# A change to a kernel

A Trainium2 kernel in raw Bass. Each change is traced through the code before it is run; then its result is given, and at the end why.

## The inputs

From the reference program:

~~~python
D_MODEL = 1024
BATCH = 1
SEQ = 256
DEPTH = 2
N_META = 16
D_MIX = D_MODEL
POOL_WIDTH = D_MIX // 4
POOL_WINDOWS = (2, 4, 8, 16)
POOL_GROUP = POOL_WIDTH // len(POOL_WINDOWS)
CONV_WIDTH = D_MIX // 4
CONV_K = 3
GLA_WIDTH = D_MIX // 2
GLA_HEADS = 4
GLA_DV = GLA_WIDTH // GLA_HEADS
GLA_DK = GLA_DV // 2
GLA_KW = GLA_HEADS * GLA_DK
GLA_GATE_RANK = 16
GLA_TAU = 16.0
GLA_CHUNK = 64
D_FF = 2816
FFN_RESID = 0.5
EPS = 1e-6
PROJ_SIZES = (POOL_WIDTH, CONV_WIDTH, CONV_WIDTH, CONV_WIDTH, GLA_KW, GLA_KW, GLA_WIDTH, GLA_GATE_RANK, GLA_WIDTH)
D_PROJ = sum(PROJ_SIZES)
kernel_name = 'hymba_pool_conv_gla_macaron_block'
_drawn_inputs = setup_inputs
def setup_inputs(seed: int = 0) -> dict:
    key = jax.random.key(seed)
    ks = jax.random.split(key, 22)
    f32 = jnp.float32
    nrm = lambda k, shape, s: jax.random.normal(k, shape, f32) * s
    gain = lambda k, shape: 1.0 + 0.02 * jax.random.normal(k, shape, f32)
    return {
        'x': nrm(ks[0], (BATCH, SEQ, D_MODEL), 1.0),
        'meta': nrm(ks[1], (N_META, D_MODEL), 1.0),
        'ffn1_pre': gain(ks[2], (DEPTH, D_MODEL)),
        'ffn1_post': gain(ks[3], (DEPTH, D_MODEL)),
        'ffn1_wg': nrm(ks[4], (DEPTH, D_MODEL, D_FF), D_MODEL ** -0.5),
        'ffn1_wu': nrm(ks[5], (DEPTH, D_MODEL, D_FF), D_MODEL ** -0.5),
        'ffn1_wd': nrm(ks[6], (DEPTH, D_FF, D_MODEL), D_FF ** -0.5),
        'mix_pre': gain(ks[7], (DEPTH, D_MODEL)),
        'mix_post': gain(ks[8], (DEPTH, D_MODEL)),
        'w_in': nrm(ks[9], (DEPTH, D_MODEL, D_PROJ), D_MODEL ** -0.5),
        'pool_w': nrm(ks[10], (DEPTH, len(POOL_WINDOWS), POOL_GROUP, POOL_GROUP), POOL_GROUP ** -0.5),
        'pool_scale': gain(ks[11], (DEPTH, POOL_WIDTH)),
        'conv_w': nrm(ks[12], (DEPTH, CONV_K, CONV_WIDTH), CONV_K ** -0.5),
        'gla_w2': nrm(ks[13], (DEPTH, GLA_GATE_RANK, GLA_KW), GLA_GATE_RANK ** -0.5),
        'gla_b2': nrm(ks[14], (DEPTH, GLA_KW), 0.01),
        'gla_norm': gain(ks[15], (DEPTH, GLA_WIDTH)),
        'w_out': nrm(ks[16], (DEPTH, D_MIX, D_MODEL), D_MIX ** -0.5),
        'ffn2_pre': gain(ks[17], (DEPTH, D_MODEL)),
        'ffn2_post': gain(ks[18], (DEPTH, D_MODEL)),
        'ffn2_wg': nrm(ks[19], (DEPTH, D_MODEL, D_FF), D_MODEL ** -0.5),
        'ffn2_wu': nrm(ks[20], (DEPTH, D_MODEL, D_FF), D_MODEL ** -0.5),
        'ffn2_wd': nrm(ks[21], (DEPTH, D_FF, D_MODEL), D_FF ** -0.5),
    }
def setup_inputs(seed=0):
    import zlib
    import numpy as np
    out = dict(_drawn_inputs(seed))
    spreads = {}
    factors = {'ffn1_post': 3.232,
     'mix_post': 2.691,
     'pool_scale': 12.181,
     'gla_b2': 8.0,
     'gla_norm': 13.593,
     'ffn2_pre': 4.072,
     'ffn2_post': 16.417}
    for name, (base, spread) in spreads.items():
        noise = np.random.default_rng([zlib.crc32(name.encode()), seed]).standard_normal(out[name].shape)
        drawn = base * np.exp(spread * noise) if base else spread * noise
        out[name] = __import__('jax').numpy.asarray(drawn.astype(out[name].dtype))
    for name, factor in factors.items():
        out[name] = (out[name] * factor).astype(out[name].dtype)
    return out
~~~

## The kernel

This version passes the check below. Parts that the changes do not touch are left out, as marked.

~~~python
from contextlib import ExitStack
import numpy as np
import concourse.bass as bass
from concourse import mybir
ALU = mybir.AluOpType
ACT = mybir.ActivationFunctionType
F32 = mybir.dt.float32
F32R = mybir.dt.float32r
I32 = mybir.dt.int32
U32 = mybir.dt.uint32
P = 128
NMETA = 16
# ... lines 13 to 17 left out
HEADS = 4
# ... lines 19 to 29 left out
PROJ = (("v0", 1536), ("v1", 1792), ("pool", 0), ("cb", 256), ("cc", 512), ("cu", 768), ("g0", 2064), ("g1", 2320))
OUT = {name: n + 1 for n, name in enumerate(("q", "k", "pool", "cb", "cc", "cu", "g0", "g1"))}
# ... lines 32 to 38 left out
def shape_constants(T):
# ... lines 40 to 42 left out
    for g, w in enumerate(POOL_WINDOWS):
        at = P + (g // 2) * T
        c[(g % 2) * 64:(g % 2) * 64 + 64, at:at + T] = 1.0 / np.minimum(t + 1, w)
    s, t = np.arange(P)[:, None] % 32, np.arange(32)[None, :]
    at = P + 2 * T
    c[:, at:at + 32] = (s // BASE == t // BASE) & (s <= t)
    for n, bs in enumerate(LEVELS):
        at += 32
        c[:, at:at + 32] = (s // bs == t // bs) & (s % bs < bs // 2) & (t % bs >= bs // 2)
    return c
def trunk(nc, x, meta, ffn1_pre, ffn1_post, ffn1_wg, ffn1_wu, ffn1_wd, mix_pre, mix_post, w_in,
# ... lines 54 to 56 left out
    T = SEQ + NMETA
    DEPTH = w_in.shape[0]
# ... lines 59 to 62 left out
    for layer in range(DEPTH):
        for kind in ("ffn1", "mix", "ffn2"):
            last = layer == DEPTH - 1
            phases.append(dict(
                kind=kind, layer=layer, u0=u0, b=len(phases),
                f=2 * layer + (kind == "ffn2"),
                m=layer,
                t_in=NMETA if last and kind == "ffn2" else 0,
                t_out=NMETA if last and kind != "ffn1" else 0))
            u0 += MIX_UNITS if kind == "mix" else FFN_UNITS
    NB = len(phases)
    def weights(ph):
        wg, wu, wd = (ffn1_wg, ffn1_wu, ffn1_wd) if ph["kind"] == "ffn1" else (ffn2_wg, ffn2_wu, ffn2_wd)
# ... lines 76 to 78 left out
    with ctx:
        def sb(name, shape, dt=F32):
            return ctx.enter_context(nc.sbuf_tensor(name, shape, dt))
        def sem(name):
            return ctx.enter_context(nc.semaphore(name))
# ... lines 84 to 94 left out
        w_glow = sb("w_glow", [P, DEPTH * KT, NMETA])
        ones = sb("ones", [P, T])
        par = sb("par", [P, P])
        r_pre = sb("r_pre", [P, T])
        eps = sb("eps", [P, 1])
        tables = sb("tables", [P, 32])
        w2 = sb("w2", [NMETA, DEPTH, 256])
# ... lines 102 to 107 stand in the diff
        stats = mean4[:, 0:24].rearrange("p (t n) -> p t n", t=2)
        moments, last_ms, last_rms, last_inv = (mean4[:, 24 + 4 * i:28 + 4 * i].rearrange("p (t n) -> p t n", t=2)
                                                for i in range(4))
        def mask(n, rows, cols):
            at = P + 2 * T + n * 32
            return cst[0:rows, at:at + cols].bitcast(U32)
        ffn_floats = 2 * FT * T + 8 * T
        PAD = 16
        mix_floats = (6 * 2 + 4 * 4 + 2 * HEADS + 4 + 2 + 8) * T + 1536 + 8 * 32 + 4 * TAIL + 2 * (2 + T) + 2 * T // BASE
# ... lines 117 to 139 left out
        la = place("la", [P, 2, T])
# ... lines 141 to 143 left out
        kd = place("kd", [P, 2, 2, T])
        v_tok = place("v_tok", [P, 3, 512])
        s_all = place("s_all", [P, 2, HEADS, T])
# ... lines 147 to 153 left out
        z_pad = place("z_pad", [P, 2, 2 + T])
        glow = z_pad[0:NMETA, 0, 2:2 + T]
        y_tmp = sq_odd
        r_sq = g_out[:, 3, :]
        v_end = v_tok[:, 2, P:2 * P]
        inv_dec = lt
# ... lines 160 to 165 stand in the diff
                                 for i in range(3))
        ps = ctx.enter_context(nc.psum_tensor("ps", [P, 8, 512], F32))
        raw_in = [sem(f"raw_in{i}") for i in range(RING)]
        unit_hi = sem("unit_hi")
        unit_lo = sem("unit_lo")
        unit_used = sem("unit_used")
# ... lines 172 to 187 left out
        staged = [sem(f"staged{i}") for i in range(4)]
        par_ready = sem("par_ready")
        h_ready = sem("h_ready")
        xh_ready = sem("xh_ready")
        xl_ready = sem("xl_ready")
        sq_ready = sem("sq_ready")
# ... lines 194 to 200 stand in the diff
        post_bc = sem("post_bc")
        eps_set = sem("eps_set")
        dve = sem("dve")
        gate_ready = sem("gate_ready")
        silu_done = sem("silu_done")
        up_evac = sem("up_evac")
# ... lines 207 to 222 left out
        m_evac = sem("m_evac")
# ... lines 224 to 249 left out
        o_inv = sem("o_inv")
        og_done = sem("og_done")
        o_bc = sem("o_bc")
# ... lines 253 to 255 left out
        glow_out = sem("glow_out")
# ... lines 257 to 266 left out
        for name, _, per in rows:
            C[name] = (n_rows, per)
            n_rows += DEPTH * per
        n_first = DEPTH * rows[0][2]
# ... lines 271 to 274 left out
        def load_rows(eng, name, src, per, landed):
# ... lines 276 to 280 left out
            eng.dma_start(par_rows[r0:r0 + DEPTH * per, :], by_tile).then_inc(landed, 16)
        def f32(ap):
            return ap.bitcast(F32)
        def quarters(x_, t0):
            return x_[:, t0:T].rearrange("p (j t) -> p j t", j=4)
        def squares(blk, pair):
            if phases[blk]["kind"] == "mix":
                return sq_odd if pair % 2 else dec[:, pair // 2]
            return sq_all[:, 2 * pair:2 * pair + 2]
        def spread(ph_t0, n):
            w = (T - ph_t0) // 4
            src = ps[:, 4:8, 0:w]
            return src if n == 1 else src.unsqueeze(1).to_broadcast([P, n, 4, w])
# ... lines 294 to 296 left out
        def proj_from(ph, name):
            if name in ("q", "cb", "g0", "g1"):
# ... lines 299 to 303 left out
        def _(sp):
# ... lines 305 to 322 left out
            def constant_loads():
                sp.dma_start(cst[:, P:], consts[:, P:]).then_inc(masks_in, 16)
                sp.dma_start(w2[:, :, :], gla_w2.rearrange("l r n -> r l n")).then_inc(mix_in, 16)
                for l in range(DEPTH):
# ... lines 327 to 333 left out
            for ph in phases:
                u0, layer = ph["u0"], ph["layer"]
                if ph["kind"] != "mix":
# ... lines 337 to 353 left out
                    if ph["b"] == NB - 1:
                        for half in range(2):
# ... lines 356 to 363 left out
                            if half == 0:
                                sp.wait_ge(unit_used, u0 + UP_UNITS + RING)
                                sp.dma_start(last_gain[:, :], ffn2_post[layer:layer + 1, :].to_broadcast([P, D]))\
# ... lines 367 to 398 left out
        def _(act):
            dummies = iter(range(tables.shape[1]))
            def load_table(function):
                n = next(dummies)
                act.activation(tables[:, n:n + 1], ones[:, 0:1], function)
# ... lines 404 to 408 left out
            load_table(ACT.Copy)
            def high(slot, n, arrived, free):
                act.wait_ge(raw_in[slot], arrived)
                act.wait_ge(unit_used, free)
                act.activation(w_hi[:, slot, 0:n], raw[:, slot, 0:n], ACT.Copy).then_inc(unit_hi, 1)
            def high_unit(u, n):
                high(u % RING, n, 32 * (u // RING + 1), u + 1)
            def split_h(bnd, gain, layer, t0):
                for kk in range(KT):
                    act.wait_ge(h_ready, 8 * bnd + kk + 1)
                    act.activation(x_hi[:, kk, t0:T], h[:, kk, t0:T], ACT.Copy,
                                   scale=col(gain, layer, kk)).then_inc(xh_ready, 1)
                    act.activation(f[:, kk, t0:T], h[:, kk, t0:T], ACT.Square).then_inc(sq_ready, 1)
            def pair_evac(blk, pair, bank, t0, sem_, count):
                src = ps[:, bank:bank + 2, 0:T - t0]
                mix = phases[blk]["kind"] == "mix"
                if pair < 3:
# ... lines 426 to 428 left out
                    act.activation(f[:, 2 * pair:2 * pair + 2, t0:T], src, ACT.Copy).then_inc(pair_out, 1)
                else:
                    if mix:
# ... lines 432 to 437 left out
            def high_x(kk):
                act.wait_ge(h_ready, kk + 1)
                act.activation(x_hi[:, kk, :], h[:, kk, :], ACT.Copy, scale=col("ffn1_pre", 0, kk)).then_inc(xh_ready, 1)
            def first_high():
                tiles = lambda w: w[:, 0].rearrange("p (s n) -> p s n", s=2)[:, :, 512:1024]
                act.wait_ge(raw_in[0], 32)
                act.activation(tiles(w_hi), tiles(raw), ACT.Copy).then_inc(unit_hi, 1)
            def first_part(s_, arrived):
                act.wait_ge(arrived, 16)
                act.activation(w_hi[:, 0, 1024 * s_:1024 * s_ + 512], raw[:, 0, 1024 * s_:1024 * s_ + 512], ACT.Copy)\
# ... lines 448 to 463 left out
            load_table(ACT.Sqrt)
            for ph in phases:
                u0, layer, bnd, t0 = ph["u0"], ph["layer"], ph["b"], ph["t_in"]
                if bnd:
                    split_h(bnd, {"ffn1": "ffn1_pre", "mix": "mix_pre", "ffn2": "ffn2_pre"}[ph["kind"]], layer, t0)
                w4 = (T - t0) // 4
# ... lines 470 to 479 stand in the diff
                    fi = ph["f"]
                    def group(parity, ua, i4, i32, idx, dst, first=False):
                        high(ua % RING, UNIT, i32 + 32 * (ua // RING + 1), i4 + (ua + 1))
                        if first:
                            load_table(ACT.Silu)
                        act.wait_ge(gate_ready, idx)
# ... lines 486 to 489 left out
                        act.activation(dst, up[:, parity, :, t0:T], ACT.Copy).then_inc(hid_hi_ready, 1)
# ... lines 491 to 496 left out
                    if bnd == NB - 1:
# ... lines 498 to 505 left out
                    for pair in range(KT // 2):
# ... lines 507 to 509 left out
                        for j in range(4):
# ... lines 511 to 513 left out
                            elif j < 3 and bnd < NB - 1:
                                high_unit(u, UNIT)
                        pair_evac(bnd, pair, 4 + 2 * (pair % 2), t0, unit_used, last_of(ph, UP_UNITS + 4 * pair + 3))
                else:
                    m, t1 = ph["m"], ph["t_out"]
# ... lines 519 to 528 left out
                    def scores_out(j):
                        act.wait_ge(job_mm, JOBS * m + j + 1)
                        bank = job_bank(j)
                        if j < JOBS - 2:
                            bs = 2 * BASE << (j - 1)
                            hf = bs // 2
                            for o in range(0, P, bs):
                                src = ps[o:o + hf, bank:bank + 2, 0:4 * hf].rearrange("p r (g t) -> p r g t", g=4)
                                dst = s_all[o:o + hf, :, :, o + hf:o + bs].rearrange("p c (a r) t -> p r (c a) t", r=2)
                                last = act.activation(dst, src, ACT.Copy)
                        elif j == JOBS - 2:
                            last = act.activation(
                                s_all[:, 0, :, P:2 * P].rearrange("p (a r) t -> p r a t", r=2),
                                ps[:, bank:bank + 2, 0:2 * P].rearrange("p r (a t) -> p r a t", a=2), ACT.Copy)
                        else:
                            for c, at in ((0, 2 * P), (1, P)):
                                src = ps[:, bank:bank + 2, 2 * TAIL * c:2 * TAIL * (c + 1)]
                                last = act.activation(
# ... lines 547 to 553 stand in the diff
                    act.activation(lt[:, :, :], la[:, :, :], ACT.Abs).then_inc(lt_step, 1)
                    act.wait_ge(lt_step, 3 * m + 1)
                    act.activation(lt[:, :, :], lt[:, :, :], ACT.Exp, scale=-1.0).then_inc(lt_step, 1)
                    act.wait_ge(lt_step, 3 * m + 2)
                    act.activation(lt[:, :, :], lt[:, :, :], ACT.Ln, bias=1.0).then_inc(lt_step, 1)
                    ahead(4)
                    ahead(5)
                    act.wait_ge(unit_used, last_of(ph, 2))
                    act.activation(v[:, 0:2, :], ps[:, 6:8, 0:T], ACT.Copy)
                    act.activation(v_end[:, 0:64].rearrange("p (h t) -> p h t", h=2), ps[:, 6:8, T - 32:T],
                                   ACT.Copy).then_inc(v_out, 1)
# ... lines 565 to 568 left out
                    act.activation(v[:, 2:4, :], ps[:, 0:2, 0:T], ACT.Copy)
                    act.activation(v_end[:, 64:128].rearrange("p (h t) -> p h t", h=2), ps[:, 0:2, T - 32:T],
                                   ACT.Copy).then_inc(v_out, 1)
# ... lines 572 to 574 left out
                    for ch in range(2):
                        act.activation(v_tok[:, ch, :], ps[:, ch, :], ACT.Copy)
                    act.activation(v_tok[:, 2, 0:P], ps[:, 6, 0:P], ACT.Copy).then_inc(vt_out, 1)
# ... lines 578 to 586 left out
                    for o in range(0, P, 32):
                        last = act.activation(s_all[o:o + 32, :, :, o:o + 32].rearrange("p c (a r) t -> p r (c a) t", r=2),
                                              s_c[o:o + 32], ACT.Copy)
# ... lines 590 to 593 left out
                    def high_y(dst, src, **kw):
                        act.activation(dst, src, ACT.Copy, **kw).then_inc(y_hi, 1)
                    act.wait_ge(pool_mm, m + 1)
                    for a in range(2):
                        high_y(yq_hi[:, a, t1:T], ps[:, 2 + a, t1:T], scale=col("pool_scale", layer, a))
# ... lines 599 to 602 left out
                    for a in range(2):
                        act.wait_ge(y_ready, 6 * m + a + 1)
                        high_y(yq_hi[:, 2 + a, t1:T], c_cu[:, a, t1:T])
                    for p_ in range(2):
                        act.wait_ge(o_mm, 2 * m + p_ + 1)
                        act.activation(o_sq2[:, p_, :, t1:T], ps[:, 4 + 2 * p_:6 + 2 * p_, t1:T], ACT.Square)\
                           .then_inc(o_sq, 1)
                    act.wait_ge(o_sum, m + 1)
                    act.activation(la[:, 0, t1:T], ps[:, 3, t1:T], ACT.Sqrt, bias=eps[:, :], scale=1.0 / P)\
                       .then_inc(o_root, 1)
                    load_table(ACT.Silu)
                    for n in range(2):
                        act.wait_ge(m_evac, EVACS * m + OUT[("g0", "g1")[n]])
# ... lines 616 to 622 stand in the diff
                    ahead(13)
                    ahead(14)
                    load_table(ACT.Sqrt)
                    ahead(15)
                    for pair in range(2):
                        pair_evac(bnd, pair, 2 * pair, t1, unit_used, last_of(ph, 11))
                    ahead(16)
                    pair_evac(bnd, 2, 4, t1, half_done, m + 1)
                    pair_evac(bnd, 3, 6, t1, unit_used, last_of(ph, 13))
                t_end = ph["t_out"] if ph["kind"] == "mix" else t0
                act.wait_ge(ss_post, bnd + 1)
                w4 = (T - t_end) // 4
                act.activation(mean4[:, 0:w4], ps[:, 3, 0:w4], ACT.Sqrt, bias=eps[:, :],
                               scale=1.0 / D).then_inc(post_root, 1)
        @block.vector
        def _(v_):
# ... lines 639 to 649 left out
            def tok(r, a, t0):
                return r[:, t0:T].unsqueeze(1).to_broadcast([P, a, T - t0])
            def new_h(bnd, post, pre, layer, layer_pre, t0):
                def low_x(kk):
                    v_.wait_ge(xh_ready, 8 * bnd + kk + 1)
                    v_.scalar_tensor_tensor(x_lo[:, kk, t0:T], h[:, kk, t0:T], col(pre, layer_pre, kk),
                                            f32(x_hi[:, kk, t0:T]), ALU.mult, ALU.subtract).then_inc(xl_ready, 1)
                c = {}
                def scale(kk, n):
# ... lines 659 to 661 left out
                    c[kk] = c[kk + n - 1] = mark(v_.tensor_tensor(fq, fq, spread(t0, n), ALU.mult))
                def add(kk):
                    v_.wait_ge(dve, c[kk])
                    v_.scalar_tensor_tensor(h[:, kk, t0:T], f[:, kk, t0:T], col(post, layer, kk),
                                            h[:, kk, t0:T], ALU.mult, ALU.add).then_inc(h_ready, 1)
# ... lines 667 to 675 left out
                invert(pre_root, bnd + 1, pre_inv, phases[bnd]["t_in"])
                if phases[bnd]["kind"] == "mix":
                    v_.wait_ge(pre_inv, bnd + 1)
                    v_.wait_ge(glow_mm, phases[bnd]["m"] + 1)
                    w4 = T // 4
                    for j in range(4):
                        rows_ = slice(32 * j, 32 * j + NMETA)
                        last = v_.tensor_tensor(glow[:, j * w4:(j + 1) * w4], ps[rows_, 5, 0:w4], root4[rows_, 0:w4],
                                                ALU.mult)
                    last.then_inc(glow_out, 1)
                for kk in range(6, KT):
                    low_x(kk)
            def invert(root, count, done, t0):
                w4 = (T - t0) // 4
                v_.wait_ge(root, count)
                v_.reciprocal(root4[:, 0:w4], mean4[:, 0:w4]).then_inc(done, 1)
            def last_rows(u0):
# ... lines 693 to 695 left out
                def gained(tt, half):
                    cols = slice(half * 512, half * 512 + 512)
                    return v_.scalar_tensor_tensor(out_tok[:, tt, cols], ps[:, 4 + 2 * half + tt, :], 0.5,
                                                   last_gain[:, cols], ALU.mult, ALU.mult)
# ... lines 700 to 708 left out
                for tt in range(2):
# ... lines 710 to 714 left out
                    v_.scalar_tensor_tensor(last_ms[:, tt, 0:1], moments[:, tt, 0:1], moments[:, tt, 0:1],
                                            moments[:, tt, 1:2], ALU.mult, ALU.add).then_inc(tok_ms, 1)
# ... lines 717 to 720 left out
                    for half in range(2):
                        cols = slice(half * 512, half * 512 + 512)
                        v_.wait_ge(ends_tr, 2 + KT + 2 * tt + half + 1)
                        v_.scalar_tensor_tensor(out_tok[:, tt, cols], out_tok[:, tt, cols], last_inv[:, tt, 0:1],
                                                ps[:, 2 * tt + half, :], ALU.mult, ALU.add)\
                          .then_inc(staged[2 * tt + half], 1)
            def other_parameters():
# ... lines 728 to 730 left out
                for name in ("ffn1_post", "ffn2_post"):
                    cs = slice(C[name][0], C[name][0] + DEPTH * KT)
                    last = v_.tensor_scalar(par[:, cs], par[:, cs], 0.5, None, ALU.mult)
# ... lines 734 to 736 left out
            v_.memset(ones[:, :], 1.0).then_inc(ones_set, 1)
# ... lines 738 to 755 left out
            def low_x(kk):
                v_.wait_ge(xh_ready, kk + 1)
                v_.scalar_tensor_tensor(x_lo[:, kk, :], h[:, kk, :], col("ffn1_pre", 0, kk),
                                        f32(x_hi[:, kk, :]), ALU.mult, ALU.subtract).then_inc(xl_ready, 1)
# ... lines 760 to 777 left out
            invert(pre_root, 1, pre_inv, 0)
            POST = {"ffn1": "ffn1_post", "mix": "mix_post", "ffn2": "ffn2_post"}
            PRE = {"ffn1": "ffn1_pre", "mix": "mix_pre", "ffn2": "ffn2_pre"}
            for ph in phases:
                u0, layer, bnd, t0 = ph["u0"], ph["layer"], ph["b"], ph["t_in"]
                low_unit(u0 + 3, UNIT)
                if ph["kind"] != "mix":
                    fi = ph["f"]
# ... lines 786 to 792 stand in the diff
                        v_.tensor_tensor(gate[:, parity, :, t0:T], ps[:, bank:bank + 2, 0:T - t0],
                                         tok(r_pre, 2, t0), ALU.mult).then_inc(gate_ready, 1)
                        v_.tensor_tensor(up[:, parity, :, t0:T], ps[:, bank + 2:bank + 4, 0:T - t0],
                                         tok(r_pre, 2, t0), ALU.mult).then_inc(up_evac, 1)
                        low((ua + 1) % RING, UNIT, i4 + (ua + 2))
                    group(0, u0 + RING, 0, GROUPS * fi + 1, first=True)
                    with v_.Fori(0, GROUPS // 2) as i:
# ... lines 800 to 802 left out
                    if bnd == NB - 1:
                        last_rows(u0)
                        continue
                    for pair in range(KT // 2):
                        last_pair = pair == KT // 2 - 1
                        for j in range(4):
# ... lines 809 to 811 left out
                            elif j < 3 and bnd < NB - 1:
                                low_unit(u, UNIT)
                        if bnd == 0 and pair == 1:
                            other_parameters()
                            v_.wait_ge(glow_in, 16 * DEPTH)
                            c0 = C["mix_pre"][0]
                            v_.tensor_tensor(w_glow[:, :, :], w_glow[:, :, :],
                                             par[:, c0:c0 + DEPTH * KT].unsqueeze(2).to_broadcast([P, DEPTH * KT, NMETA]),
                                             ALU.mult).then_inc(glow_ready, 1)
                    t_end = t0
                else:
                    m, t_end = ph["m"], ph["t_out"]
                    t1, tz = t_end, proj_from(ph, "cc")
# ... lines 825 to 828 left out
                    def exponents(j):
# ... lines 830 to 833 left out
                        if j == 0:
# ... lines 835 to 837 left out
                            ref = mid[:, :, :].unsqueeze(3).to_broadcast([P, 2, T // BASE, BASE])
                            v_.scalar_tensor_tensor(by_block(d, BASE, T), ref, -0.5, bb, ALU.mult, ALU.add)\
                              .then_inc(dec_arg, 1)
                        elif j < JOBS - 1:
# ... lines 842 to 844 left out
                            ref = bb[:, :, :, hf - 1:hf].to_broadcast([P, 2, n // bs, hf])
# ... lines 846 to 848 left out
                        else:
                            ref = b[:, :, 2 * P - 1:2 * P]
                            v_.tensor_tensor(d[:, :, 0:2 * P], ref.to_broadcast([P, 2, 2 * P]), b[:, :, 0:2 * P],
                                             ALU.subtract)
                            v_.tensor_tensor(d[:, :, 2 * P:T], b[:, :, 2 * P:T], ref.to_broadcast([P, 2, TAIL]),
# ... lines 854 to 862 left out
                    def k_decay(j):
# ... lines 864 to 868 left out
                        v_.tensor_tensor(keys(kd[:, j % 2]), keys(k), keys(d), ALU.mult).then_inc(k_dec, 1)
                    def take_scores(j):
# ... lines 871 to 875 left out
                        last = v_.copy_predicated(
                            s_c[:, :, :, :], mask(j, P, 32).unsqueeze(1).unsqueeze(1).to_broadcast([P, 2, 4, 32]), src)
                        if j < TAILED:
                            last = v_.copy_predicated(
                                s_last[:, :, :], mask(j, P, 32)[:, TAIL:32].unsqueeze(1).to_broadcast([P, 2, TAIL]),
                                ps[:, bank:bank + 2, P:P + TAIL])
                        last.then_inc(cp_out, 1)
                    def low_y(n, kk, src):
                        v_.wait_ge(y_hi, 8 * m + n)
                        hi, lo = (yq_hi, yq_lo) if kk < 4 else (x_hi, x_lo)
                        v_.tensor_tensor(lo[:, kk, t1:T], src, f32(hi[:, kk, t1:T]), ALU.subtract).then_inc(y_lo, 1)
                    def out_of_psum(name, dst, bank, used, by=r_pre):
                        ta = proj_from(ph, name)
                        v_.wait_ge(unit_used, last_of(ph, used))
                        v_.tensor_tensor(dst[:, :, ta:T], ps[:, bank:bank + 2, ta:T], tok(by, 2, ta), ALU.mult)\
                          .then_inc(m_evac, 1)
                    v_.wait_ge(z_mm, m + 1)
                    for a in range(2):
                        last = v_.tensor_scalar(la[:, a, :], ps[:, 4 + a, 0:T], col("gla_b2", layer, a),
                                                TAU * LOG_DECAY_MIN, ALU.add, ALU.max)
                    last.then_inc(z_out, 1)
                    v_.wait_ge(unit_used, last_of(ph, 1))
                    v_.scalar_tensor_tensor(q[:, :, t1:T], ps[:, 0:2, t1:T], 0.125, tok(r_pre, 2, t1), ALU.mult, ALU.mult)\
                      .then_inc(m_evac, 1)
                    v_.wait_ge(r2_out, m + 1)
                    out_of_psum("k", k[:, :, :], 2, 1, by=r_sq)
                    v_.wait_ge(lt_step, 3 * m + 3)
                    flat = lambda x_: x_[:, :, :].rearrange("p a t -> p (a t)")
                    c = mark(v_.scalar_tensor_tensor(flat(la), flat(la), 0.0, flat(lt), ALU.min, ALU.subtract))
                    v_.wait_ge(dve, c)
                    for a in range(2):
                        c = mark(v_.tensor_tensor_scan(b[:, a, :], ones[:, 0:T], la[:, a, :], 0.0, ALU.mult, ALU.add))
# ... lines 908 to 939 left out
                    for a in range(2):
                        v_.wait_ge(y_hi, 8 * m + a + 1)
                        v_.scalar_tensor_tensor(yq_lo[:, a, t1:T], ps[:, 2 + a, t1:T], col("pool_scale", layer, a),
                                                f32(yq_hi[:, a, t1:T]), ALU.mult, ALU.subtract).then_inc(y_lo, 1)
                    v_.wait_ge(m_evac, EVACS * m + OUT["cc"])
                    v_.wait_ge(unit_used, last_of(ph, 7))
                    v_.tensor_tensor(z_pad[:, :, 2 + tz:2 + T], ps[:, 0:2, tz:T], c_cu[:, :, tz:T], ALU.mult).then_inc(m_evac, 1)
                    v_.wait_ge(m_evac, EVACS * m + OUT["cu"])
                    for a in range(2):
                        c = mark(v_.tensor_scalar(c_cu[:, a, t1:T], z_pad[:, a, 2 + t1:2 + T], col("conv_w", layer, 4 + a),
                                                  None, ALU.mult))
                    for j in (1, 0):
                        for a in range(2):
                            v_.wait_ge(dve, c - 1)
                            c = mark(v_.scalar_tensor_tensor(c_cu[:, a, t1:T], z_pad[:, a, j + t1:j + T],
                                                             col("conv_w", layer, 2 * j + a), c_cu[:, a, t1:T],
                                                             ALU.mult, ALU.add))
                    for a in range(2):
                        v_.wait_ge(dve, c - 1 + a)
                        v_.tensor_tensor(c_cu[:, a, t1:T], c_cu[:, a, t1:T], c_b[:, a, t1:T], ALU.mult).then_inc(y_ready, 1)
                    ahead(10)
                    for a in range(2):
                        low_y(a + 3, 2 + a, c_cu[:, a, t1:T])
# ... lines 963 to 965 left out
                    v_.reciprocal(la[:, 1, t1:T], la[:, 0, t1:T]).then_inc(o_inv, 1)
                    def gated(a):
                        v_.wait_ge(g_silu, 2 * m + a // 2 + 1)
                        return v_.scalar_tensor_tensor(y_head[:, a, t1:T], ps[:, 4 + a, t1:T], col("gla_norm", layer, a),
                                                       g_out[:, a, t1:T], ALU.mult, ALU.mult)
                    gated(0)
                    gated(1)
                    out_of_psum("g1", g_out[:, 2:4, :], 0, 9)
# ... lines 974 to 982 stand in the diff
                    low_y(8, 7, y_head[:, 3, t1:T])
                    for j in range(12, 17):
                        ahead(j)
                for n in range(2):
                    v_.wait_ge(sq_pair, 5 * bnd + 4 + n)
                    last = v_.tensor_copy(f[:, 6 + n, t_end:T], ps[:, 6 + n, 0:T - t_end])
# ... lines 989 to 991 left out
                new_h(bnd + 1, POST[ph["kind"]], PRE[nx["kind"]], layer, nx["layer"], t_end)
        @block.gpsimd
        def _(pool):
# ... lines 995 to 1020 left out
            for ph in phases:
# ... lines 1022 to 1024 left out
                if ph["kind"] != "mix":
                    fi = ph["f"]
                    def group(parity, idx, dst_hi, dst_lo):
                        pool.wait_ge(silu_done, idx)
                        pool.wait_ge(up_evac, idx + 2)
                        pool.tensor_tensor(up[:, parity, :, t0:T], gate[:, parity, :, t0:T],
                                           up[:, parity, :, t0:T], ALU.mult).then_inc(hid_mul, 1)
# ... lines 1032 to 1039 left out
                    if bnd < NB - 1:
                        add_squares(bnd, 3, t0)
                else:
# ... lines 1043 to 1051 left out
                    pool.memset(kd[:, 1], 0.0)
# ... lines 1053 to 1056 left out
                    def q_decay(j):
# ... lines 1058 to 1069 left out
                        pool.tensor_tensor(queries(qd[:, j % 2]), queries(q), queries(dec[:, j % 2]), ALU.mult)\
# ... lines 1071 to 1087 left out
                    own(pool.tensor_tensor(y_tmp[lo_, 0, :], win_a[lo_, 0, now], inv_count[lo_, 0], ALU.mult))
                    own(pool.tensor_tensor(y_tmp[hi_, 0, :], win_b[hi_, 0, now], inv_count[hi_, 0], ALU.mult))
                    own(pool.tensor_tensor(win_a[:, 1, now], win_b[:, 1, now], win_b[:, 1, back(4)], ALU.add))
                    q_decay(4)
                    own(pool.tensor_tensor(y_tmp[lo_, 1, :], win_a[lo_, 1, now], inv_count[lo_, 1], ALU.mult))
                    own(pool.tensor_tensor(win_b[hi_, 1, now], win_a[hi_, 1, now], win_a[hi_, 1, back(8)], ALU.add))
                    own(pool.tensor_tensor(y_tmp[hi_, 1, :], win_b[hi_, 1, now], inv_count[hi_, 1], ALU.mult))
# ... lines 1095 to 1101 left out
        def _(pe):
# ... lines 1103 to 1106 left out
            def unit(slot, count, view, k_list, m_list, bank, xs, t0, k_first, k_last, high=None, low=None,
                     m_sets=None, after=None, before_last=None, at=-1, between=None):
                pe.wait_ge(unit_lo, count)
                xh, xl = xs
                m_sets = m_sets or [m_list]
                def low_part(kk, kg, ms_):
                    pe.wait_ge(*low(kg))
                    for mm in ms_:
                        last = pe.matmul(ps[:, bank + mm, 0:T - t0], view(w_hi, kk, mm), xl[:, kg, t0:T],
                                         start=False, stop=kg == k_last)
                    return last
                for n, ms_ in enumerate(m_sets):
                    for kk, kg in enumerate(k_list):
                        if before_last and n == len(m_sets) - 1 and kk == at % len(k_list):
                            before_last()
                        outs = [ps[:, bank + mm, 0:T - t0] for mm in ms_]
                        if high:
                            pe.wait_ge(*high(kg))
                        for o, mm in zip(outs, ms_):
                            if not high:
                                last = mm3(o, view(w_hi, kk, mm), view(w_lo, kk, mm), xh[:, kg, t0:T], xl[:, kg, t0:T],
                                           kg == k_first, kg == k_last)
                            else:
                                pe.matmul(o, view(w_hi, kk, mm), xh[:, kg, t0:T], start=kg == k_first, stop=False)
                                pe.matmul(o, view(w_lo, kk, mm), xh[:, kg, t0:T], start=False, stop=False)
                        if high and kk:
                            low_part(kk - 1, kg - 1, ms_)
                    if high:
                        last = low_part(kk, kg, ms_)
                    if after and n < len(m_sets) - 1 and after[n] is not None:
                        last.then_inc(after[n], 1)
                    if between and n == 0:
                        between()
# ... lines 1140 to 1149 left out
            def add_tile(bank, src, t0, first, last):
                w4 = (T - t0) // 4
                for j in range(4):
                    ins = pe.matmul(ps[32 * j:32 * j + 32, bank, 0:w4], ones[:, 0:32],
                                    src[:, t0 + j * w4:t0 + (j + 1) * w4], start=first, stop=last)
                return ins
            def spread_roots(t0, done):
                w4 = (T - t0) // 4
                for j in range(4):
                    ins = pe.matmul(ps[:, 4 + j, 0:w4], ones[32 * j:32 * j + 1, 0:P], root4[32 * j:32 * j + 1, 0:w4],
                                    start=True, stop=True)
                ins.then_inc(done, 1)
            def sum_pairs(blk, t0):
                pe.wait_ge(sq_acc, blk + 1)
                if phases[blk]["kind"] == "mix":
                    pe.wait_ge(pair_out, 4 * blk + 2)
                add_tile(3, squares(blk, 0)[:, 0], t0, True, False)
                if phases[blk]["kind"] == "mix":
# ... lines 1168 to 1170 left out
            def sum_tile(blk, t0, n):
                pe.wait_ge(sq_pair, 5 * blk + 4 + n)
                last = add_tile(3, squares(blk, 3)[:, n], t0, False, n == 1)
                if n == 1:
                    last.then_inc(ss_post, 1)
            def opening(ph, view_of, t0):
# ... lines 1177 to 1189 stand in the diff
                                         stop=True)
                    last.then_inc(z_mm, 1)
                def with_low(j):
# ... lines 1193 to 1200 stand in the diff
                        for mm in range(4):
                            ta = first_token(mm)
                            last = pe.matmul(ps[:, mm, ta - t0:T - t0], view(w_hi, kk, mm), x_lo[:, kg, ta:T],
                                             start=False, stop=kg == KT - 1)
                    last.then_inc(unit_used, 1)
                def first_units():
                    def products(w, j, k_list):
                        view = view_of(j)
                        for kk in k_list:
                            kg = 4 * j + kk
                            pe.wait_ge(xh_ready, kg + 1)
                            for mm in range(4):
                                pe.matmul(ps[:, mm, 0:T], view(w, kk, mm), x_hi[:, kg, :],
                                          start=kg == 0 and w is w_hi, stop=False)
# ... lines 1215 to 1232 left out
                for j in range(2 if bnd else 0):
# ... lines 1234 to 1236 left out
                    for kk in range(4):
                        kg = 4 * j + kk
                        pe.wait_ge(xh_ready, 8 * bnd + kg + 1)
                        for mm in range(4):
                            ta = first_token(mm)
                            o = ps[:, mm, ta - t0:T - t0]
                            pe.matmul(o, view(w_hi, kk, mm), x_hi[:, kg, ta:T], start=kg == 0, stop=False)
                            pe.matmul(o, view(w_lo, kk, mm), x_hi[:, kg, ta:T], start=False, stop=False)
# ... lines 1245 to 1253 left out
                if ph["kind"] == "mix":
                    pe.wait_ge(glow_ready, 1)
                    w4 = T // 4
                    for kk in range(KT):
                        for j in range(4):
                            last = pe.matmul(ps[32 * j:32 * j + NMETA, 5, 0:w4], w_glow[:, ph["layer"] * KT + kk, :],
                                             h[:, kk, j * w4:(j + 1) * w4], start=kk == 0, stop=kk == KT - 1)
# ... lines 1261 to 1268 stand in the diff
            def last_down(d0, hid_tile, ups):
                def products(half, j, tt):
                    u = d0 + len(LAST_K) * half + j
                    nk, k0 = LAST_K[j], sum(LAST_K[:j])
                    o = ps[:, 4 + 2 * half + tt, :]
                    rows_ = slice(NMETA + tt * P, NMETA + (tt + 1) * P)
                    w = lambda w_, kk: w_[:, u % RING, kk * 512:(kk + 1) * 512]
                    pe.wait_ge(unit_lo, u + 1 + RING)
                    for kk in range(nk):
                        kg = k0 + kk
                        if half == 0 and tt == 0:
                            pe.wait_ge(*hid_tile(kg))
                        pe.matmul(o, hid_hi[:, kg, rows_], w(w_hi, kk), start=kg == 0, stop=False)
                        pe.matmul(o, hid_lo[:, kg, rows_], w(w_hi, kk), start=False, stop=False)
                        last = pe.matmul(o, hid_hi[:, kg, rows_], w(w_lo, kk), start=False, stop=kg == FT - 1)
# ... lines 1284 to 1303 left out
            def stay_warm(bank, products):
                for _ in range(products):
                    pe.matmul(ps[:, bank, 0:T], ones[:, 0:P], ones[:, :], start=True, stop=True)
# ... lines 1307 to 1330 left out
            for ph in phases:
                u0, layer, bnd, t0 = ph["u0"], ph["layer"], ph["b"], ph["t_in"]
                xs = (x_hi, x_lo)
                if ph["kind"] != "mix":
                    fi = ph["f"]
                    def group(parity, ja, i4, idx):
                        pe.wait_ge(up_evac, idx)
                        for j in range(2):
                            u = u0 + ja + j
                            unit(u % RING, i4 + (u + 1 + RING), up_view(u % RING), range(4 * j, 4 * j + 4), range(4),
# ... lines 1341 to 1347 stand in the diff
                    d0 = u0 + UP_UNITS
                    hid = (hid_hi, hid_lo)
                    pe.wait_ge(up_evac, GROUPS * fi + GROUPS + 1)
                    def hid_tile(kg):
                        return (hid_lo_ready, GROUPS * fi + kg // 2 + 1 + 2)
                    if bnd == NB - 1:
                        last_down(d0, hid_tile, GROUPS * fi + GROUPS + 2)
                        continue
                    for pair in range(KT // 2):
# ... lines 1357 to 1363 left out
                        for j, nk in enumerate(DOWN_K):
# ... lines 1365 to 1368 left out
                            if pair == 3 and j == 3:
                                kw = dict(m_sets=[[0], [1]], after=[tile_done])
# ... lines 1371 to 1377 left out
                else:
                    m, t1 = ph["m"], ph["t_out"]
                    t_end = t1
# ... lines 1381 to 1393 left out
                    def wait_out(name):
                        pe.wait_ge(m_evac, EVACS * m + OUT[name])
# ... lines 1396 to 1399 left out
                    def job(j):
# ... lines 1401 to 1403 left out
                        def score(s0, rows, r, at, a, s, t):
                            h_ = slice(64 * r, 64 * r + 64)
                            n = t.stop - t.start
                            return pe.matmul(ps[s0:s0 + rows, bank + r, at:at + n], kd[h_, j % 2, a, s], qd[h_, j % 2, a, t],
# ... lines 1408 to 1439 left out
                    for hh in range(HEADS):
                        for ch in range(2):
                            pe.transpose(ps[:, ch, hh * P:(hh + 1) * P], v[:, hh, ch * P:(ch + 1) * P], ident)
# ... lines 1443 to 1465 left out
                    for a in range(2):
                        last = pe.matmul(ps[:, 2 + a, t1:T], wp[:, layer, a, :], y_tmp[:, a, t1:T], start=True, stop=True)
# ... lines 1468 to 1474 left out
                    for hh in range(HEADS):
                        vv = v_tok[:, :, hh * P:(hh + 1) * P]
                        o = ps[:, 4 + hh]
                        pe.matmul(o[:, t1:T], vv[:, 0], s_all[:, 0, hh, t1:T], start=True, stop=False)
                        pe.matmul(o[:, P:T], vv[:, 1], s_all[:, 1, hh, 0:P + TAIL], start=False, stop=False)
                        rows_ = slice(32 * hh, 32 * hh + 32)
                        last = pe.matmul(o[:, 2 * P:T], v_tok[rows_, 2, 0:P], s_last[rows_, hh % 2], start=False, stop=True)
                        if hh % 2:
                            last.then_inc(o_mm, 1)
                    wait_out("cu")
                    part("g1", 0, 0, 4)
                    wait_out("g0")
                    for hh in range(HEADS):
                        pe.wait_ge(o_sq, 2 * m + hh // 2 + 1)
                        last = pe.matmul(ps[32 * hh:32 * hh + 32, 3, t1:T], ones[:, 0:32], o_sq2[:, hh // 2, hh % 2, t1:T],
                                         start=True, stop=True)
                    last.then_inc(o_sum, 1)
                    part("g1", 0, 4, KT)
                    def out_unit(j, bank, **kw):
                        u = u0 + j
# ... lines 1495 to 1512 stand in the diff
                    sum_tile(bnd, t1, 0)
                    sum_tile(bnd, t1, 1)
                stay_warm(2, 1)
                pe.wait_ge(post_root, bnd + 1)
                stay_warm(3, 1)
                pe.wait_ge(post_inv, bnd + 1)
                pe.wait_ge(pair_out, 4 * bnd + 4)
                spread_roots(t_end, post_bc)
# ... lines 1521 to 1524 left out
def kernel(**inputs):
# ... lines 1526 to 1530 left out
    args = [nc.dram_tensor(n, a.shape, mybir.dt.from_np(a.dtype), kind="ExternalInput").ap()
            for n, a in arrays.items()]
    out = nc.dram_tensor("out", inputs["x"].shape, F32, kind="ExternalOutput").ap()
# ... lines 1534 to 1536 left out
~~~

## The check

Each version is built for the chip and then run in the instruction-level simulator with its race detector on. The run must end, and the outputs must be finite and agree with the reference within bounds. A version can fail by a data race, a semaphore race, a deadlock, NaN or inf, wrong values, a read of memory that it has not written, or a refusal by the build. The simulator fills memory that was never written with NaN and refuses most reads of bytes that still belong to an earlier tile. The race detector takes semaphore waits and drains, with what follows from them, as order. Queue order serves between TensorE's matmuls and transposes, except in the row-tile case below; on another engine it does not order a compute instruction's write after an earlier compute instruction's read, whatever the distance. It also counts as data races, when nothing orders them, two engines on one PSUM bank and 32-partition quadrant, reads included; two matmuls from different row tiles of one tiling mode into one bank and quadrant; and two Pool instructions in which different Q7 cores both read or both write the same 16 partitions, the cores being counted from each operand's start partition. A wait on an engine's compute instruction covers its earlier compute instructions. Most reads of SBUF or PSUM bytes last written under another tensor's name are refused, padding included.

## Change 1, to the kernel above

~~~diff
--- before.py
+++ after.py
@@ -102,6 +102,8 @@
         wp = sb("wp", [P, DEPTH, 2, P])
         ident = cst[:, 0:P]
         inv_count = cst[:, P:P + 2 * T].rearrange("p (a t) -> p a t", a=2)
+        r_mem = nc.dram_tensor("r_mem", [NB, 4, T // 4], F32, kind="Internal").ap()
+        o_mem = nc.dram_tensor("o_mem", [DEPTH, HEADS, T], F32, kind="Internal").ap()
         sq_odd = sb("sq_odd", [P, 2, T])
         mean4 = sb("mean4", [P, T // 4])
         root4 = sb("root4", [P, T // 4])
@@ -160,6 +162,7 @@
         c_b = lt
         y_head = v
         o_sq2 = kd
+        o_inverse = kd[:, :, :, :].rearrange("p j a t -> p (j a) t")
         f_flat = f[:, :, :].rearrange("p k t -> p (k t)")
         n_win = 2 * (PAD + T)
         pool_in, win_a, win_b = (f_flat[:, i * n_win:(i + 1) * n_win].rearrange("p (a t) -> p a t", a=2)
@@ -194,7 +197,8 @@
         ss_pre = sem("ss_pre")
         pre_root = sem("pre_root")
         pre_inv = sem("pre_inv")
-        pre_bc = sem("pre_bc")
+        r_stored = sem("r_stored")
+        o_stored = sem("o_stored")
         r_pre_out = sem("r_pre_out")
         post_root = sem("post_root")
         post_inv = sem("post_inv")
@@ -470,10 +474,13 @@
                 act.wait_ge(ss_pre, bnd + 1)
                 act.activation(mean4[:, 0:w4], ps[:, 4, 0:w4], ACT.Sqrt, bias=eps[:, :],
                                scale=1.0 / D).then_inc(pre_root, 1)
+                act.wait_ge(pre_inv, bnd + 1)
+                act.dma_start(r_mem[bnd, :, 0:w4], root4[0:P:32, 0:w4]).then_inc(r_stored, 16)
                 if bnd:
                     high_unit(u0 + 3, UNIT)
-                act.wait_ge(pre_bc, bnd + 1)
-                act.activation(quarters(r_pre, t0), spread(t0, 1), ACT.Copy).then_inc(r_pre_out, 1)
+                act.wait_ge(r_stored, 16 * (bnd + 1))
+                act.dma_start(quarters(r_pre, t0), r_mem[bnd:bnd + 1, :, 0:w4].to_broadcast([P, 4, w4]))\
+                   .then_inc(r_pre_out, 16)
                 if bnd == 0:
                     high_unit(3, UNIT)
                 if ph["kind"] != "mix":
@@ -547,7 +554,7 @@
                                     s_all[:, c, :, at:at + TAIL].rearrange("p (a r) t -> p r a t", r=2),
                                     src.rearrange("p r (a t) -> p r a t", a=2), ACT.Copy)
                         last.then_inc(act_out, 1)
-                    act.wait_ge(r_pre_out, bnd + 1)
+                    act.wait_ge(r_pre_out, 16 * (bnd + 1))
                     act.activation(r_sq, r_pre[:, :], ACT.Square).then_inc(r2_out, 1)
                     act.preload_act_table_set("natural_log_exp_and_others")
                     act.wait_ge(z_out, m + 1)
@@ -616,7 +623,12 @@
                         act.activation(g_out[:, 2 * n:2 * n + 2, t1:T], g_out[:, 2 * n:2 * n + 2, t1:T], ACT.Silu)\
                            .then_inc(g_silu, 1)
                         if n == 0:
+                            act.wait_ge(o_inv, m + 1)
+                            act.dma_start(o_mem[m, :, t1:T], la[0:P:32, 1, t1:T]).then_inc(o_stored, 16)
                             ahead(12)
+                            act.wait_ge(o_stored, 16 * (m + 1))
+                            act.dma_start(o_inverse[:, :, t1:T], o_mem[m:m + 1, :, t1:T].to_broadcast([P, HEADS, T - t1]))\
+                               .then_inc(o_bc, 16)
                     for a in range(4):
                         act.wait_ge(y_ready, 6 * m + a + 3)
                         high_y(x_hi[:, 4 + a, t1:T], y_head[:, a, t1:T])
@@ -786,7 +798,7 @@
                     def group(parity, ua, i4, idx, first=False):
                         low(ua % RING, UNIT, i4 + (ua + 1))
                         if first:
-                            v_.wait_ge(r_pre_out, bnd + 1)
+                            v_.wait_ge(r_pre_out, 16 * (bnd + 1))
                         v_.wait_ge(unit_used, i4 + (ua + 2))
                         v_.wait_ge(hid_lo_ready, idx)
                         bank = 4 * parity
@@ -974,9 +986,9 @@
                     gated(2)
                     gated(3).then_inc(og_done, 1)
                     v_.wait_ge(og_done, m + 1)
-                    v_.wait_ge(o_bc, m + 1)
+                    v_.wait_ge(o_bc, 16 * (m + 1))
                     for a in range(4):
-                        v_.tensor_tensor(y_head[:, a, t1:T], y_head[:, a, t1:T], ps[:, 4 + a, t1:T], ALU.mult)\
+                        v_.tensor_tensor(y_head[:, a, t1:T], y_head[:, a, t1:T], o_inverse[:, a, t1:T], ALU.mult)\
                           .then_inc(y_ready, 1)
                         if a > 0:
                             low_y(a + 4, 3 + a, y_head[:, a - 1, t1:T])
@@ -1177,13 +1189,8 @@
                 u0, bnd = ph["u0"], ph["b"]
                 def first_token(mm):
                     return ph["t_out"] if ph["kind"] == "mix" and mm < 2 else t0
-                def spread_pre():
-                    pe.wait_ge(pre_inv, bnd + 1)
-                    if ph["kind"] == "mix":
-                        pe.wait_ge(glow_out, ph["m"] + 1)
-                    spread_roots(t0, pre_bc)
                 def decay_gate():
-                    pe.wait_ge(r_pre_out, bnd + 1)
+                    pe.wait_ge(glow_out, ph["m"] + 1)
                     pe.wait_ge(mix_in, 48)
                     for a in range(2):
                         last = pe.matmul(ps[:, 4 + a, 0:T], w2[:, ph["layer"], a * P:(a + 1) * P], glow, start=True,
@@ -1193,8 +1200,6 @@
                     view = view_of((u0 + j) % RING)
                     for kk in range(4):
                         kg = 4 * j + kk
-                        if ph["kind"] == "mix" and kg == 2 or bnd == 0 and kg == 7:
-                            spread_pre()
                         if ph["kind"] == "mix" and kg == 5:
                             decay_gate()
                         pe.wait_ge(xl_ready, 8 * bnd + kg + 1)
@@ -1261,8 +1266,6 @@
                     last.then_inc(glow_mm, 1)
                 if bnd:
                     with_low(0)
-                    if ph["kind"] != "mix":
-                        spread_pre()
                     with_low(1)
                 else:
                     with_low(1)
@@ -1341,7 +1344,7 @@
                                  4 * parity, xs, t0, 0, KT - 1)
                     pe.wait_ge(up_evac, GROUPS * fi + 1)
                     opening(ph, up_view, t0)
-                    pe.wait_ge(r_pre_out, bnd + 1)
+                    pe.wait_ge(pre_root, bnd + 1)
                     with pe.Fori(0, GROUPS // 2) as i:
                         for g in (1, 2):
                             group(g % 2, 2 * g, i * 4, i * 2 + (GROUPS * fi + g + 1))
@@ -1495,18 +1498,12 @@
                         kh = 4 * (j % 2)
                         unit(u % RING, u + 1 + RING, k_view(u % RING, 4, 512), range(kh, kh + 4), range(4),
                              bank, xs if kh else (yq_hi, yq_lo), t1, 0, KT - 1, **kw)
-                    def spread_o():
-                        pe.wait_ge(o_inv, m + 1)
-                        pe.wait_ge(og_done, m + 1)
-                        for hh in range(HEADS):
-                            last = pe.matmul(ps[:, 4 + hh, t1:T], ones[32 * hh:32 * hh + 1, 0:P],
-                                             la[32 * hh:32 * hh + 1, 1, t1:T], start=True, stop=True)
-                        last.then_inc(o_bc, 1)
                     pe.wait_ge(o_root, m + 1)
                     y_waits = dict(high=lambda kg: (y_hi, 8 * m + kg + 1), low=lambda kg: (y_lo, 8 * m + kg + 1))
-                    out_unit(10, 0, m_sets=[[2, 3], [0, 1]], between=lambda: wait_out("g1"), before_last=spread_o, at=2,
+                    out_unit(10, 0, m_sets=[[2, 3], [0, 1]], between=lambda: wait_out("g1"),
                              **y_waits)
                     out_unit(11, 0, **y_waits)
+                    pe.wait_ge(og_done, m + 1)
                     out_unit(12, 4)
                     out_unit(13, 4, m_sets=[[0, 1], [2], [3]], after=[half_done, tile_done])
                     sum_pairs(bnd, t1)
~~~

### Trace

1. The hunks, in order:
- New DRAM `r_mem` [6, 4, 68] and `o_mem` [2, 4, 272].
- `o_inverse`, a [P, 4, T] view of `kd`.
- `pre_bc` goes; `r_stored` and `o_stored` come.
- ACT stores `root4[0:P:32]` to `r_mem`, then loads it broadcast into `r_pre`. `r_pre_out` now rises by 16.
- ACT's wait before `r_sq` is rescaled to 16.
- ACT stores `la[0:P:32, 1]` to `o_mem` and loads it into `o_inverse`. `o_bc` rises by 16.
- DVE's FFN wait on `r_pre_out` is rescaled.
- DVE's `o_bc` wait is rescaled, and the multiply reads `o_inverse` instead of banks 4 to 7.
- PE: `spread_pre` goes, and `decay_gate` waits `glow_out` instead of `r_pre_out`.
- PE's two `spread_pre` calls go.
- PE's FFN wait becomes `pre_root`.
- PE's `spread_o` goes, and a wait on `og_done` stands before unit 12.

2. Shapes of the r path. `root4[0:P:32, 0:w4]` names partitions 0, 32, 64, 96 and w4 columns. `r_mem[bnd, :, 0:w4]` is [4, w4]. With t0=0, w4=68; with t0=16, w4=64, inside 68. `quarters(r_pre, t0)` is [P, 4, w4], and the source broadcasts [1, 4, w4] to it. `add_tile` puts quarter j on partitions 32j to 32j+31, so each row of `r_mem` is quarter j. The partition stride is on dim 0 of a DMA. The values and bounds are right.

3. Is the DRAM round trip ordered? ACT waits `pre_inv` at bnd+1, which the reciprocal writing `root4` increments. The store raises `r_stored` by 16, and ACT waits `16 * (bnd + 1)` before issuing the load. The Trainium skill's DMA page asks for exactly such a completion wait between dependent DMAs. One store is in flight at a time, since ACT waits out each one. This closes.

4. Can `root4` be rewritten while the store reads it? The next writer is DVE's inversion of the post norm, behind `post_root`. ACT raises that after its own `r_stored` wait. This closes.

5. Can the load into `r_pre` overwrite values still being read? The readers of the previous phase are DVE evacuations and ACT's `r_sq`. The DVE ones precede `invert(pre_root, ...)`, whose increment ACT awaits. `r_sq` raises `r2_out`, awaited by DVE before that same inversion. This closes.

6. Who reads the new `r_pre`, and behind what? In an FFN phase, DVE has `v_.wait_ge(r_pre_out, 16 * (bnd + 1))` when `first` is true, and later groups follow. For bnd=0 that is 16, for bnd=5 it is 96. Each load is complete before the next is issued, because the consumers' progress drives the next phase. This closes for FFN.

7. In a mix phase, ACT waits `16 * (bnd + 1)` and then squares. DVE's first use of `r_pre` is the q evacuation:
`v_.wait_ge(z_mm, m + 1)`, the `la` writes, `v_.wait_ge(unit_used, last_of(ph, 1))`, then `v_.scalar_tensor_tensor(q..., tok(r_pre, 2, t1), ...)`.
Its wait on `r2_out` comes only after that instruction. Do `z_mm` or `unit_used` carry the load's completion?

8. `z_mm` before the change: `decay_gate` waited `r_pre_out`, so the z products came after the `r_pre` write and DVE inherited the order. Now `decay_gate` waits `glow_out` and `mix_in`. `glow_out` comes from DVE itself, after `pre_inv` and `glow_mm`. None of these has `r_pre_out` behind it.

9. `unit_used` for unit 1: it is raised by `with_low(1)`, which waits `xl_ready` for kg 4 to 7. That is DVE's `low_x`, which needs `xh_ready`, raised in `split_h` before the square root on ACT. Units 0 and 1 need weights prepared before the opening. So this wait does not reach ACT's `r_pre_out` either.

10. Another possible path is DVE's `low_unit(u0 + 3, UNIT)` before the q evacuation. It needs ACT's `high_unit(u0 + 3, UNIT)`, which for bnd > 0 stands before `act.wait_ge(r_stored, ...)` and before the load is issued. That supplies no order. `z_out` runs from DVE to ACT, and `lt_step` is awaited after q. Lines 825 to 828 are left out, but a correct wait on `r_pre_out` there would need the multiple of 16, and the diff rescales nothing there.

11. Concrete run at bnd=1, m=0. DVE finishes `root4` and raises `pre_inv` to 2. ACT issues the store, does one `high_unit`, waits for `r_stored` 32, and issues the load that takes `r_pre_out` to 32. Meanwhile DVE computes glow, and PE runs units 0 and 1 with the z products. DVE clears z and reads `r_pre[:, 0:272]` for q with no order against the load's write. The skill gives each DMA a fixed cost near 2 µs, so two in series can also leave stale phase-0 scales in place. The detector needs only the missing order.

12. The o path. `la[:, 1]` is written by the reciprocal raising `o_inv`, awaited by ACT. `o_sq2` shares `kd`: its reader, the PE sums, raises `o_sum`, awaited by ACT before `o_root`, hence before the load. `o_stored` orders the two DMAs, and DVE waits `o_bc` at 16 or 32. The view [P, (j a), T] keeps `kd`'s name and is written for `t1:T`, exactly what is read. This closes.

13. PSUM banks. Out unit 12 writes banks 4 to 7, last read by `gated`, and `og_done` covers all four reads. `decay_gate` writes banks 4 and 5: ACT's root read of bank 4 precedes `pre_root`, then DVE, then `glow_out`, and the glow read of bank 5 is `glow_out` itself. These close.

14. Deadlock? ACT's wait on `o_inv` needs DVE's reciprocal, which stands before `gated` and whose own wait is on `o_root`, already issued. `ahead(12)` precedes the wait on `o_stored`. No cycle shows.

15. Ranking: the one fault found is in the first mix phase, where DVE's q evacuation reads `r_pre` while the broadcast DMA's write is unordered with it. The removed `r_pre_out` wait in `decay_gate` was the carrier, and its absence holds on every schedule. Wrong values could follow, but the unordered access is met first. The forecast is a data race on `r_pre`.

Verdict before the run: it fails with a data race (chance of passing: 5 in 100).

### Result

The version failed with a data race.

~~~text
RaceCondition: Single-core race (core 0)
READ(r_pre) without proper synchronization with prior op WRITE(r_pre) that updates r_pre_out to 32, but this READ only waited on r_pre_out >= 16. The prior op is SDMA packets on HWDGE queue of Activation (qActDynamicHW) engines 0,1,2,3,4,5,6,7,8,9,10,11,12,13,14,15 (#6 on engine 0).
Prior Instruction I-853 : ACT DMACopy wait:S[r_stored]>=32 out=[dt.float32@r_pre_set:[[272, 128], [1, 272]]] in=[dt.float32@r_mem_set+272:[[0, 128], [1, 272]]] queue=qActDynamicHW mode=Copy oob_is_err=True cce_op=AluOpType.bypass single_packet=False ant_dge_precooked=True  update:S[r_pre_out]+=16
Current Instruction I-1855 : DVE TensorScalarPtr wait:S[unit_used]>=44 out=[dt.float32@q_58_set:[[544, 128], [1, 544]]] in=[dt.float32@ps_set:[[4096, 128], [512, 2], [1, 272]], 0.125, dt.float32@r_pre_set:[[272, 128], [0, 2], [1, 272]]] op0=AluOpType.mult reverse0=False op1=AluOpType.mult reverse1=False apply_transpose=False is_tensor_scalar_addr=False is_scalar_tensor_tensor=True is_tensor_tensor_scan=False negate_second_output=False  update:S[m_evac]++1
~~~

## Trying a fix

Steps 7 to 11 found this fault. I-853 is the `r_pre` load raising `r_pre_out` to 32. I-1855 is the q evacuation, waiting `unit_used>=44`, with only phase 0's 16 behind it. DVE itself must wait for `16 * (bnd + 1)` there; its later `r_pre` reads then follow.

~~~diff
--- before.py
+++ after.py
@@ -908,4 +908,5 @@
                     last.then_inc(z_out, 1)
                     v_.wait_ge(unit_used, last_of(ph, 1))
+                    v_.wait_ge(r_pre_out, 16 * (bnd + 1))
                     v_.scalar_tensor_tensor(q[:, :, t1:T], ps[:, 0:2, t1:T], 0.125, tok(r_pre, 2, t1), ALU.mult, ALU.mult)\
                       .then_inc(m_evac, 1)
~~~

The full count, 32 at bnd=1 and 80 at bnd=4, puts each load before the q read and every later `r_pre` read on DVE. ACT issues the load before its wait on `z_out`, so no cycle forms, and the next load waits for a later `pre_inv` from DVE. The remaining risk is a fault hidden behind this one, perhaps in the o path or an order that `spread_pre` carried through left-out lines. None shows in the printed ones. Chance of passing: 87 in 100.

The patched version passed the check.

The run confirms that the added wait cures the race and that no other fault stood behind it in the simulator; the patched version was not run on a chip. The q evacuation can no longer overlap the load. "DVE itself must wait" is too strong: moving the wait on `r2_out` ahead of the q read, or having `decay_gate` wait for `r_pre_out` at `16 * (bnd + 1)`, would carry the order too.

## Why change 1 failed

The Trainium skill's DMA page says that a DMA's data has landed once the full increment has arrived, so each reader of `r_pre` here needs that count behind it, directly or through another engine. Before the change, `decay_gate` waited for `r_pre_out` ahead of the z products, and `v_.wait_ge(z_mm, m + 1)` carried the order to DVE. A chip would be exposed too, since its engines are ordered by semaphores alone; whether it reads stale scales was not run.

The trace in hindsight. The forecast was right. Steps 7 to 9 decided it, and they hold: they asked what DVE's q read waits on and found that neither `z_mm` nor `unit_used` reaches the load. Step 11 named the pair and the count of the message. Step 10 leaned partly on lines left out between the mix header and `exponents`; the message settles that doubt, since the read had waited only for `r_pre_out` at 16. The closures of the `root4`, `o_mem` and bank 4 to 7 paths agree with the patched version's pass, which supports them in the simulator, not on a chip.

To carry over. When a producer moves from an engine instruction to a DMA and a third engine's wait on it is dropped, list every reader that got its order through that engine's later semaphore, and check that each still has the DMA's full count behind it.
